# A change to a kernel

A Trainium2 kernel in raw Bass. Each change is traced through the code before it is run; then its result is given, and at the end why.

## The inputs

From the reference program:

~~~python
D_MODEL = 1024
BATCH = 1
SEQ = 1024
DEPTH = 2
N_ATTN_HEADS = 4
QK_NOPE_DIM = 128
QK_ROPE_DIM = 64
QK_HEAD_DIM = QK_NOPE_DIM + QK_ROPE_DIM
V_HEAD_DIM = 128
Q_RANK = 256
KV_RANK = 128
ATTN_WIDTH = N_ATTN_HEADS * V_HEAD_DIM
ROPE_THETA = 10000.0
Q_BLOCK = 128
CONV_CH = 512
CONV_WIDTH = 31
CONV_PAD = CONV_WIDTH // 2
D_MIX = ATTN_WIDTH + CONV_CH
IN_WIDTH = Q_RANK + KV_RANK + QK_ROPE_DIM + 2 * CONV_CH
N_EXPERTS = 16
CAPACITY_FACTOR = 2
EXPERT_FF = 1024
N_MOD = 6
EPS = 1e-6
DEPTH_2 = 1
HG_HEADS = 4
HG_KDIM = 128
HG_VDIM = 128
HG_WIDTH = HG_HEADS * HG_KDIM
CHUNK = 32
LRU_WIDTH = 512
LRU_BLOCKS = 8
LRU_BLOCK_DIM = LRU_WIDTH // LRU_BLOCKS
CONV_WIDTH_2 = 4
LRU_C = 8.0
D_MIX_2 = HG_WIDTH + LRU_WIDTH
D_IN = 4 * HG_WIDTH + 2 * LRU_WIDTH
D_FF = -(-8 * D_MODEL // (3 * 256)) * 256
_drawn_inputs = setup_inputs
def setup_inputs(seed=0):
    out = dict(first_inputs(seed))
    for name, value in second_inputs(seed + 1).items():
        if name != "x":
            out[name + "_2"] = value
    return out
def setup_inputs(seed=0):
    import zlib
    import numpy as np
    out = dict(_drawn_inputs(seed))
    spreads = {}
    factors = {'norm1_g': 4.03,
     'b_ada': 3.274,
     'q_latent_g': 8.0,
     'kv_latent_g': 4.405,
     'q_head_g': 8.0,
     'k_head_g': 8.0,
     'conv_b': 6.992,
     'conv_norm_g': 3.014,
     'conv_norm_b': 8.0,
     'norm2_g': 2.926,
     'mix_norm_w_2': 3.621,
     'hg_norm_w_2': 24.519,
     'lru_ba_2': 47.559,
     'lru_bx_2': 29.464,
     'ffn_norm_w_2': 13.245,
     'final_norm_w_2': 7.475,
     'conv_b_2': 4.688}
    for name, (base, spread) in spreads.items():
        noise = np.random.default_rng([zlib.crc32(name.encode()), seed]).standard_normal(out[name].shape)
        drawn = base * np.exp(spread * noise) if base else spread * noise
        out[name] = __import__('jax').numpy.asarray(drawn.astype(out[name].dtype))
    for name, factor in factors.items():
        out[name] = (out[name] * factor).astype(out[name].dtype)
    return out
~~~

## The kernel

This version passes the check below. Parts that the changes do not touch are left out, as marked.

~~~python
from contextlib import ExitStack, contextmanager
import numpy as np
import concourse.bass as bass
from concourse import mybir
F32 = mybir.dt.float32
F32R = mybir.dt.float32r
I32 = mybir.dt.int32
U32 = mybir.dt.uint32
ALU = mybir.AluOpType
ACT = mybir.ActivationFunctionType
AX = mybir.AxisListType
P = 128
S = 1024
D = 1024
DT = D // P
TB = S // P
HALF = 512
EPS = 1e-6
DEPTH = 2
HEADS = 4
NOPE = 128
ROPE = 64
QK = NOPE + ROPE
VD = 128
Q_RANK = 256
KV_RANK = 128
CONV_CH = 512
CT = CONV_CH // P
TAPS = 31
TAPS_PAD = 32
# ... lines 31 to 37 left out
YW = S + TAPS_PAD
IN_TILES = 12
SCALE = 1.0 / float(np.sqrt(QK))
EXPERTS = 16
# ... lines 42 to 45 left out
RAW = 6
# ... lines 47 to 49 left out
N_MOD = 6
ADA_RING = 8
LATE_RING = 4
LATE_CHUNKS = 4
LO_BUFS = 3
NEXT_RING = 4
CHUNK = 32
# ... lines 57 to 63 left out
FFT = DFF // P
# ... lines 65 to 80 left out
N_LC = _at
# ... lines 82 to 96 left out
    def __init__(self, eng, sem, base=0):
        self.eng, self.sem, self.base, self.n = eng, sem, base, 0
# ... lines 99 to 102 left out
    def wait(self, n=None):
# ... lines 104 to 107 left out
def build(nc, A):
    sem_names = {}
    with ExitStack() as top:
# ... lines 111 to 114 left out
        def sb(name, shape, dt=F32, ctx=top):
            return ctx.enter_context(nc.sbuf_tensor(new_name(name), shape, dt))
        sem_home = [top]
        def sem(name):
            assert name not in sem_names
            sem_names[name] = sem_home[0].enter_context(nc.semaphore(new_name("s_" + name)))
            return sem_names[name]
        @contextmanager
        def own_semaphores():
            before, home = set(sem_names), sem_home[0]
            with ExitStack() as mine:
                sem_home[0] = mine
                yield
                with nc.Block() as block:
                    @block.gpsimd
                    def _(pool):
                        own = sorted(sem_names[name].num for name in sem_names if name not in before)
                        for name in ("ex_gathered", "ex_scattered"):
                            if name in sem_names and name not in before:
                                pool.dma_reset(range(sem_names[name].num, sem_names[name].num + 1))
                        first = 0
                        for at in range(1, len(own) + 1):
                            if at == len(own) or own[at] != own[at - 1] + 1:
                                pool.sem_clear(range(own[first], own[at - 1] + 1))
                                first = at
                for name in set(sem_names) - before:
                    del sem_names[name]
            sem_home[0] = home
        psum = top.enter_context(nc.psum_tensor("psum", [P, 8, HALF], F32))
        def bank(i):
            return psum[:, i, :]
        def banks(i):
            return psum[:, i:i + 2, :].rearrange("p a b -> p (a b)")
# ... lines 148 to 155 left out
        sq_sum = sb("sq_sum", [P, S])
        first_w = sb("first_w", [P, 2, DT, P])
# ... lines 158 to 163 left out
        b_ada = sb("b_ada", [P, DEPTH, N_MOD, DT], F32, first_only)
        c_act = sb("c_act", [P, DT], F32, first_only)
        lcols = sb("lcols", [P, N_LC], F32, first_only)
        def cc(name):
            return const[:, CC[name][0]:CC[name][1]]
        ident, ones = cc("ident"), cc("ones")
# ... lines 170 to 305 left out
        def half_of(n):
            return slice(n * HALF, (n + 1) * HALF)
# ... lines 308 to 333 left out
        def inverse_norms(act, r, out, row, count=D):
# ... lines 335 to 340 left out
        def split_tensors(tag, K, ctx, parts=None):
# ... lines 342 to 347 left out
        def stream_tiles(sp, tiles, w, pairs, between=None):
            for b in range(2):
                sp.wait_ge(w["split"][b], 3)
                sp.dma_start(w["raw"][b][:], tiles(2 + b)).then_inc(w["loaded"][b], 16)
# ... lines 352 to 356 left out
                    sp.dma_start(w["raw"][b][:], tiles(2 * i + b)).then_inc(w["loaded"][b], 16)
# ... lines 358 to 435 left out
        def layer(l):
            with ExitStack() as ctx:
                modl = sb("modl", [P, N_MOD, DT], F32, ctx)
                gain = sb("gain", [P, 2, DT], F32, ctx)
                q_cols = {n: sb(n, [P, HEADS, TB], F32, ctx) for n in ("q_scale", "q_neg")}
                def lc(name):
                    return lcols[:, LC[name][0]:LC[name][1]]
                shift = (modl[:, 0, :], modl[:, 3, :])
                gate = (modl[:, 2, :], modl[:, 5, :])
# ... lines 445 to 475 stand in the diff
                for _ in range(n):
# ... lines 477 to 479 left out
                    acc = mix[:, HEADS + j, :]
                    dve.scalar_tensor_tensor(out=acc, in0=y[:, j, t:t + S], scalar=lc("conv_w")[:, j * TAPS_PAD + t:j * TAPS_PAD + t + 1], in1=acc,
# ... lines 482 to 484 left out
        def project(l, lcols, modl, gain, lc, shift, lat, y, mix, q):
            with ExitStack() as ctx:
# ... lines 487 to 491 left out
                gains, scaled, hi_done, full_done, h_ready, padded = [sem("pr_" + n) for n in (
# ... lines 493 to 500 left out
                with nc.Block() as block:
                    @block.sync
                    def _(sp):
                        tiles = tile_of(A["w_in"])
# ... lines 505 to 516 left out
                    def _(act):
# ... lines 518 to 522 left out
                        for k in range(DT):
# ... lines 524 to 526 left out
                            act.activation(h_hi[:, k, :], h[:, k % 2, :], ACT.Identity, scale=gain[:, 0, k:k + 1],
                                           bias=shift[0][:, k:k + 1]).then_inc(hi_done, 1)
                            act.wait_ge(hi_done, k + 1)
                            act.activation(h[:, k % 2, :], h[:, k % 2, :], ACT.Identity, scale=gain[:, 0, k:k + 1],
                                           bias=shift[0][:, k:k + 1]).then_inc(full_done, 1)
                        for j in range(CT):
                            act.activation(mix[:, HEADS + j, :], zero_row[:], ACT.Identity, scale=1.0,
                                           bias=lc("conv_b")[:, j:j + 1]).then_inc(padded, 1)
# ... lines 535 to 544 left out
                        def root(i, rank):
                            act.wait_ge(lat_summed, i + 1)
                            act.activation(lat_root[:, i, :], lat_sums[:, i * TB:(i + 1) * TB], ACT.Sqrt, bias=EPS,
                                           scale=1.0 / rank).then_inc(lat_rooted, 1)
# ... lines 549 to 719 left out
                            pool.tensor_copy(q["qs_hi"][:, two, :], q_nope[:, two, 0:P]).then_inc(staged[pair], 1)
                            pool.wait_ge(rope_loaded[pair], 64)
                            pool.tensor_copy(q["qs_rope_hi"][:, two, :], q["qs_rope"][:, two, :]).then_inc(staged[pair], 1)
                            pool.wait_ge(staged[pair], 2)
                            pool.tensor_tensor(q["qs_lo"][:, two, :], q_nope[:, two, 0:P], q["qs_hi"][:, two, :].bitcast(F32),
                                               ALU.subtract).then_inc(staged[pair], 1)
                            pool.tensor_tensor(q["qs_rope_lo"][:, two, :], q["qs_rope"][:, two, :], q["qs_rope_hi"][:, two, :].bitcast(F32),
                                               ALU.subtract).then_inc(staged[pair], 1)
# ... lines 728 to 921 left out
        def attend(l, lc, y, mix, q):
            q_nope, q_rope, v = q["q_nope"], q["q_rope"], q["v"]
            k_hi, k_lo, k_parts = q["k_hi"], q["k_lo"], q["k_parts"]
            with ExitStack() as ctx:
# ... lines 926 to 951 left out
                with nc.Block() as block:
# ... lines 953 to 1077 left out
                    def _(dve):
# ... lines 1079 to 1138 left out
                        add_row(CT - 1)
                        normalise(1, g + 3)
                        dve.wait_ge(means, 1)
# ... lines 1142 to 1148 stand in the diff
                mod_acc = [sb(f"lo_mod_acc{i}", [P, D], F32, ctx)[:] for i in range(2)]
                raw = [first_w[:, b, :, :] for b in range(2)] + [sb("lo_raw2", [P, DT, P], F32, ctx)[:]]
# ... lines 1151 to 1153 left out
                names = ("sq", "added", "scaled", "silu", "hi", "lo", "sq_done",
# ... lines 1155 to 1157 left out
                w_in = [sem(f"lo_w_in{b}") for b in range(LO_BUFS)]
# ... lines 1159 to 1162 left out
                def raw_of(n):
                    return raw[n % LO_BUFS] if n else first_out_tile()
                conv_r, r = norm_sems("cn"), norm_sems("lo")
                rows = [mix[:, HEADS + j, :] for j in range(CT)]
                var_bank, sum_bank = 6, 2
                tile_banks = (0, 4, 2)
                tiles = tile_of(A["w_out"])
                assert LATE_RING == HEADS
# ... lines 1171 to 1176 stand in the diff
                assert before_add + sum(tile_steps) == n_steps
                ends = [before_add + sum(tile_steps[:n + 1]) for n in range(DT - 1)]
                with nc.Block() as block:
                    @block.sync
                    def _(sp):
                        def load_tile(n):
                            if n > LO_BUFS:
                                sp.wait_ge(lo_split, n - LO_BUFS + 1)
                            sp.dma_start(raw_of(n), tiles(n + l * DT)).then_inc(w_in[n % LO_BUFS], 16)
                        def load_ada(first, end):
                            for q in range(first, end):
# ... lines 1188 to 1192 left out
                                row = (l * N_MOD + 2 + chunk) * DT + k
                                sp.dma_start(mix[:, q % LATE_RING, :], A["w_ada"][bass.ds(row, 1)].rearrange("a p m -> p (a m)")).then_inc(
# ... lines 1195 to 1200 stand in the diff
                        load_ada(LATE_RING, LATE_RING + before_add)
                        load_tile(2 * LO_BUFS)
# ... lines 1203 to 1211 left out
                    def _(pe):
                        def reduce_mod(c):
                            pe.wait_ge(ada_used, (c + 1) * DT)
                            mod_columns(pe, mod_psum[:, c * DT:(c + 1) * DT], mod_acc[c % 2]).then_inc(reduced, 1)
# ... lines 1216 to 1219 left out
                        for n in range(LO_BUFS):
                            pe.wait_ge(lo_split, n + 1)
                            for k in range(HEADS):
                                pe.wait_ge(lo_done, k + 1)
                                take(n, k)
                                if n == 1 and k == HEADS - 2:
                                    pe.wait_ge(added, CT - 1)
# ... lines 1227 to 1236 left out
                        for n in range(LO_BUFS, DT):
# ... lines 1238 to 1244 left out
                            for c in [c for c in range(1, LATE_CHUNKS) if ends[n - 2] < (c + 1) * DT <= ends[n - 1]]:
                                reduce_mod(c)
                        b = (DT - 1) % LO_BUFS
                        for half in range(2):
# ... lines 1249 to 1254 stand in the diff
                        def low_part(k):
                            dve.wait_ge(hi_done, k + 1)
                            dve.tensor_tensor(mix_lo[:, k, :], mix[:, k, :], mix_hi[:, k, :].bitcast(F32),
# ... lines 1258 to 1267 left out
                        def mod_steps(first, end):
                            for q in range(first, end):
# ... lines 1270 to 1273 left out
                                elif chunk >= 2:
                                    dve.wait_ge(reduced, chunk - 1)
                                mod_product(dve, mod_acc[chunk % 2], mix[:, q % LATE_RING, :], k).then_inc(ada_used, 1)
                        def add_square(n):
# ... lines 1278 to 1280 left out
                            dve.tensor_tensor(sq_sum[:], sq[:, 0, :] if n == 1 else sq_sum[:], sq[:, n % 2, :], ALU.add).then_inc(x_sq_added, 1)
# ... lines 1282 to 1292 left out
                        for j in range(CT):
                            dve.tensor_tensor(rows[j], rows[j], acc[:], ALU.mult).then_inc(scaled, 1)
# ... lines 1295 to 1301 left out
                        dve.wait_ge(reduced, 1)
                        dve.tensor_tensor(gate, mod_psum[:, 0:DT], b_ada[:, bass.ds(l, 1), 2, :].rearrange("p l j -> p (l j)"),
                                          ALU.add).then_inc(mods_done, 1)
                        dve.wait_ge(mods_done, 1)
                        for n in range(DT - 1):
# ... lines 1307 to 1309 left out
                            first = ends[n - 1] if n else before_add
# ... lines 1311 to 1318 left out
                            mod_steps(first + 1, ends[n])
                        n, last_banks = DT - 1, tile_banks[(DT - 1) % LO_BUFS]
                        for half in range(2):
                            at = half_of(half)
# ... lines 1323 to 1331 stand in the diff
                            b = n % LO_BUFS
                            if n:
                                act.wait_ge(w_in[b], 16 * (n // LO_BUFS + min(b, 1)))
                            if n >= LO_BUFS:
                                act.wait_ge(w_used, n - LO_BUFS + 1)
                            act.copy(w_hi[b][:], raw_of(n)).then_inc(hi_split, 1)
                        def square(j):
                            if j >= 2:
                                act.wait_ge(added, max(1, j - 2))
                            act.activation(sq[:, j % 2, :], rows[j], ACT.Square).then_inc(sq_done, 1)
                        act.copy(mix_hi[:, 0, :], mix[:, 0, :]).then_inc(hi_done, 1)
                        split_high(0)
                        square(0)
                        for k in range(1, HEADS):
                            act.copy(mix_hi[:, k, :], mix[:, k, :]).then_inc(hi_done, 1)
# ... lines 1347 to 1353 left out
                        for j in range(CT):
                            act.wait_ge(scaled, j + 1)
                            act.activation(rows[j], rows[j], ACT.Silu, scale=lc("conv_g")[:, j:j + 1],
                                           bias=lc("conv_nb")[:, j:j + 1]).then_inc(silu, 1)
                            act.wait_ge(silu, j + 1)
                            act.copy(mix_hi[:, HEADS + j, :], rows[j]).then_inc(hi_done, 1)
# ... lines 1360 to 1368 left out
                        for half in range(2):
# ... lines 1370 to 1376 stand in the diff
                token = sb("slot_token", [P, EXPERTS], F32, ctx)
                with ExitStack() as running:
                    raw = raw + [sb(f"ex_raw{i}", [P, 4, HALF], F32, running)[:] for i in range(len(raw), RAW - 1)]
                    raw.append(first_w[:].rearrange("p b k m -> p (b k m)").rearrange("p (a n) -> p a n", n=HALF))
                    hi, lo = ([sb(f"ex_{n}{i}", [P, 4, HALF], F32R, running) for i in range(SPLIT_EARLY)] for n in ("hi", "lo"))
# ... lines 1382 to 1389 stand in the diff
            sp.wait_ge(w_lo, 1)
# ... lines 1391 to 1408 stand in the diff
                assert CAP == P and S // 2 == HALF
                halves = sb("rt_halves", [P, TB // 2, 2, EXPERTS], F32, ctx)
                def quadrant(q):
                    return slice(q * 2 * EXPERTS, (q + 1) * 2 * EXPERTS)
                assert 4 * 2 * EXPERTS == P
                states = sq_sum[:, 0:HALF]
                per_quadrant = CAP // 4
                best, place = (sq_sum[:, HALF + n * per_quadrant:HALF + (n + 1) * per_quadrant] for n in range(2))
                place = place.bitcast(U32)
                best_row, place_row = (sq_sum[quadrant(0), HALF + n * CAP:HALF + (n + 1) * CAP] for n in range(1, 3))
# ... lines 1419 to 1421 left out
                def best_steps(r):
# ... lines 1423 to 1444 stand in the diff
                    return slice(row, row + 1)
# ... lines 1446 to 1452 stand in the diff
                                    sp.wait_ge(ada_used, q - NEXT_RING + 1)
                                row = nxt * N_MOD * DT + q
                                sp.dma_start(ada[q % NEXT_RING][:], A["w_ada"][bass.ds(row, 1)].rearrange("a p m -> p (a m)")).then_inc(
# ... lines 1456 to 1459 left out
                        for j in range(RAW):
                            if j not in WITH_MIX:
                                load_piece(sp, raw[j], 0, j).then_inc(loaded[j], 16)
                        load_ada(NEXT_RING, NEXT_RING + 2)
                        for t in range(TB):
                            sp.wait_ge(row_copied[t % 2], t // 2 + 1)
                            sp.dma_start(h2_rows[t * P:(t + 1) * P, :], rows[:, t % 2, :]).then_inc(rows_out[t % 2], 16)
                            load_ada(NEXT_RING + 2 + 2 * t, NEXT_RING + 4 + 2 * t)
                        for b in range(2):
# ... lines 1469 to 1485 stand in the diff
                        for blk in range(TB):
                            b = blk % 2
# ... lines 1488 to 1494 stand in the diff
                                for half in range(2):
# ... lines 1496 to 1518 stand in the diff
                                [P, TB // 2, EXPERTS]), ALU.mult).then_inc(aff_done, 1)
                        dve.wait_ge(aff_copied, 1)
# ... lines 1521 to 1533 left out
                        first, take = (pick[:, i, :] for i in range(2))
                        dve.tensor_tensor(slot_gate[:], chosen[:, 1, 0, :], flip_psum[:, 1, 1, :], ALU.max).then_inc(slots_done, 1)
# ... lines 1536 to 1540 left out
                        dve.tensor_copy(slots[:], token[:]).then_inc(slots_done, 1)
# ... lines 1542 to 1552 left out
                    def _(pe):
                        def mod_row_step(q):
                            c, k = divmod(q, DT)
                            pe.wait_ge(ada_in[q % NEXT_RING], 16 * (q // NEXT_RING + 1))
                            for half in range(2):
# ... lines 1558 to 1573 stand in the diff
                        pe.wait_ge(aff_done, 2)
                        for b in range(TB // 2):
# ... lines 1576 to 1581 stand in the diff
                                pe.wait_ge(row_copied[b], blk // 2)
                            for k in range(DT):
                                mm = pe.transpose(banks(2 + 4 * b)[:, k * P:(k + 1) * P], h[:, k, blk * P:(blk + 1) * P], ident)
# ... lines 1585 to 1591 left out
                        pe.transpose(back_psum[:, 2 * EXPERTS:4 * EXPERTS], best_row, both).then_inc(back, 1)
# ... lines 1593 to 1595 left out
                        if n_rows:
                            pe.wait_ge(row_taken, 4)
                            for j in range(DT // 2):
                                mm = pe.transpose(psum[:, cols_bank, j * P:(j + 1) * P], mod_rows[:, j * P:(j + 1) * P], ident)
                            mm.then_inc(mod_turned, 1)
        def expert_pieces(l):
            def load(sp, buf, e, j):
# ... lines 1603 to 1609 stand in the diff
                          for n, early in (("hi", hi), ("lo", lo)))
                xe = sb("xe", [P, D], F32, ctx)
                xe_hi, xe_lo = (sb("xe_" + n, [P, DT, P], F32R, ctx) for n in ("hi", "lo"))
# ... lines 1613 to 1635 left out
                turn_bank = (0, 1)
                hid_bank = (4, 5)
                silu_table = sb("silu_table", [P, 1], F32, ctx)
                def in_bank(i):
                    return bank(i).rearrange("p (k m) -> p k m", m=P)
                def four(b):
                    return slice(4 * b, 4 * b + 4)
                with nc.Block() as block:
# ... lines 1644 to 1775 left out
                    def _(act):
                        def split_hi(e, j):
# ... lines 1778 to 1780 left out
                                act.wait_ge(w_used, n - PARTS + 1)
                            act.copy(hi[j % PARTS][:], raw[j % RAW][:]).then_inc(w_hi, 1)
# ... lines 1783 to 1789 stand in the diff
                        def silu(e, f):
                            act.wait_ge(w_used, PIECES * e + 4 * f + 2)
                            act.activation(act_g[:, f, :], bank(2 * f), ACT.Silu).then_inc(silu_done, 1)
                        def output(e):
                            act.wait_ge(w_used, PIECES * e + PIECES)
                            act.wait_ge(ye_free, e + 1)
                            for o in range(2):
                                act.activation(ye[:, o * HALF:(o + 1) * HALF], bank(6 + o), ACT.Copy,
                                               scale=slot_gate[:, bass.ds(e, 1)]).then_inc(ye_done, 1)
                        def expert(e, more):
                            act.activation(silu_table[:], slot_gate[:, 0:1], ACT.Silu).then_inc(table_set, 1)
# ... lines 1801 to 1821 left out
                        act.wait_ge(w_used, PIECES * EXPERTS)
                        for o in range(2):
                            act.activation(last_hi[:, o * HALF:(o + 1) * HALF], bank(6 + o), ACT.Copy,
                                           scale=slot_gate[:, last:last + 1]).then_inc(last_hi_done, 1)
# ... lines 1826 to 1832 left out
                        for half in range(2):
                            act.wait_ge(x_added, DT + half)
                            act.activation(sq[:, (DT - 1) % 2, half_of(half)], x[:, DT - 1, half_of(half)], ACT.Square).then_inc(sq_done, 1)
                        inverse_norms(act, r, norm_bank, sq_sum)
                    @block.vector
                    def _(dve):
                        def split_lo(e, j):
                            dve.wait_ge(w_hi, PIECES * e + j + 1)
                            dve.tensor_tensor(lo[j % PARTS][:], raw[j % RAW][:], hi[j % PARTS][:].bitcast(F32), ALU.subtract).then_inc(w_lo, 1)
# ... lines 1842 to 1849 stand in the diff
                            dve.tensor_tensor(hid[:, f, :], act_g[:, f, :], bank(2 * f + 1), ALU.mult).then_inc(hid_done, 1)
                        def hidden_lo(e, f):
                            dve.wait_ge(hid_hi_done, 2 * e + f + 1)
                            dve.tensor_tensor(hid_lo[:, four(f), :], in_bank(hid_bank[f]), hid_hi[:, four(f), :].bitcast(F32),
# ... lines 1854 to 1876 left out
                        dve.tensor_scalar(onehot[:], token_row[:], token[:, last:last + 1], None, ALU.is_equal).then_inc(hot, 1)
# ... lines 1878 to 1901 left out
        def second(out):
            def s2(name):
                return scols[:, SC[name][0]:SC[name][1]]
            with ExitStack() as outer:
                parts = {n: [sb(f"w2_{n}{b}", [P, DT, P], F32R, outer) for b in range(2)] for n in ("hi", "lo")}
                with ExitStack() as ctx:
                    mix = sb("mix2", [P, DT, S], F32, ctx)
# ... lines 1909 to 1958 left out
                        tiles = tile_of(A["w_in"])
# ... lines 1960 to 2584 left out
                            sp.dma_start(so["raw"][b][:], tile_of(A["w_gate_up"])(b)).then_inc(next_in[b], 16)
# ... lines 2586 to 3188 left out
    def cols(v, rows=P):
# ... lines 3190 to 3209 left out
    w_in, layer_cols, w_uq, w_uk, w_uv = [], [], [], [], []
# ... lines 3211 to 3215 left out
        latents = [w[:, Q_RANK:o2], rope, rope, w[:, :Q_RANK]]
# ... lines 3217 to 3263 left out
        "w_in": np.concatenate(w_in + [tiles(w2_tiled)]), "w_uq": np.ascontiguousarray(np.stack(w_uq)), "w_uk": np.ascontiguousarray(np.stack(w_uk)),
# ... lines 3265 to 3282 left out
~~~

## The check

Each version is built for the chip and then run in the instruction-level simulator with its race detector on. The run must end, and the outputs must be finite and agree with the reference within bounds. A version can fail by a data race, a semaphore race, a deadlock, NaN or inf, wrong values, a read of memory that it has not written, or a refusal by the build. The simulator fills memory that was never written with NaN and refuses most reads of bytes that still belong to an earlier tile. The race detector takes semaphore waits and drains, with what follows from them, as order. Queue order serves between TensorE's matmuls and transposes, except in the row-tile case below; on another engine it does not order a compute instruction's write after an earlier compute instruction's read, whatever the distance. It also counts as data races, when nothing orders them, two engines on one PSUM bank and 32-partition quadrant, reads included; two matmuls from different row tiles of one tiling mode into one bank and quadrant; and two Pool instructions in which different Q7 cores both read or both write the same 16 partitions, the cores being counted from each operand's start partition. A wait on an engine's compute instruction covers its earlier compute instructions. Most reads of SBUF or PSUM bytes last written under another tensor's name are refused, padding included.

## Change 1, to the kernel above

~~~diff
--- before.py
+++ after.py
@@ -445,31 +445,33 @@
                 mix = sb("mix", [P, DT, S], F32, ctx)
                 assert CT == HEADS == 4
                 raw = [mix[:, row:row + 2, :].rearrange("p a (b n) -> p (a b) n", n=HALF) for row in (HEADS, HEADS + 2, 0, 2)]
-                with ExitStack() as mixing:
-                    mixing.enter_context(own_semaphores())
-                    with ExitStack() as before:
-                        y = sb("y", [P, CT, YW], F32, before)
-                        latents = before.enter_context(ExitStack())
-                        lat = sb("lat", [P, 4, S], F32, latents)
-                        first_flat = first_w[:].rearrange("p b k m -> p (b k m)")
-                        q_weights = {"w_uq": first_flat[:, 0:12 * P], "w_k": first_flat[:, 12 * P:16 * P]}
-                        project(l, lcols, modl, gain, lc, shift, lat, y, mix, q_weights)
-                        latents.close()
-                        q = {"k_hi": sb("k_hi", [P, HEADS, S], F32R, before)}
-                        q.update({n: sb(n, s, F32, before) for n, s in (
-                            ("q_nope", [P, HEADS, S]), ("q_rope", [P, HEADS // 2, S]), ("v", [P, TB, HEADS * VD]))})
-                        q.update(q_cols)
-                        q.update(q_weights)
-                        with ExitStack() as whole:
-                            q.update({n: sb(n, [P, HEADS, S], F32, whole) for n in ("k_nope", "k_rope")})
-                        q.update({n: sb(n, [P, HEADS, S], F32R, before) for n in ("k_lo", "k_parts")})
-                        q.update({n: sb(n, [P, HEADS, P], F32R, before) for n in ("qs_hi", "qs_lo", "qs_rope_hi", "qs_rope_lo")})
-                        q["qs_rope"] = sb("qs_rope", [P, HEADS, P], F32, before)
-                        heads(l, lc, lat, q, y, mix)
-                        attend(l, lc, y, mix, q)
-                    conv_norm_and_mix(l, lc, mix, gate[0], modl, raw)
-                with own_semaphores():
-                    experts_part(l, lc, modl, gain, shift[1], gate[1], raw)
+                with ExitStack() as routing:
+                    with ExitStack() as mixing:
+                        mixing.enter_context(own_semaphores())
+                        with ExitStack() as before:
+                            y = sb("y", [P, CT, YW], F32, before)
+                            latents = before.enter_context(ExitStack())
+                            lat = sb("lat", [P, 4, S], F32, latents)
+                            first_flat = first_w[:].rearrange("p b k m -> p (b k m)")
+                            q_weights = {"w_uq": first_flat[:, 0:12 * P], "w_k": first_flat[:, 12 * P:16 * P]}
+                            project(l, lcols, modl, gain, lc, shift, lat, y, mix, q_weights)
+                            latents.close()
+                            q = {"k_hi": sb("k_hi", [P, HEADS, S], F32R, before)}
+                            q.update({n: sb(n, s, F32, before) for n, s in (
+                                ("q_nope", [P, HEADS, S]), ("q_rope", [P, HEADS // 2, S]), ("v", [P, TB, HEADS * VD]))})
+                            q.update(q_cols)
+                            q.update(q_weights)
+                            with ExitStack() as whole:
+                                q.update({n: sb(n, [P, HEADS, S], F32, whole) for n in ("k_nope", "k_rope")})
+                            q.update({n: sb(n, [P, HEADS, S], F32R, before) for n in ("k_lo", "k_parts")})
+                            q.update({n: sb(n, [P, HEADS, P], F32R, before) for n in ("qs_hi", "qs_lo", "qs_rope_hi", "qs_rope_lo")})
+                            q["qs_rope"] = sb("qs_rope", [P, HEADS, P], F32, before)
+                            heads(l, lc, lat, q, y, mix)
+                            attend(l, lc, y, mix, q)
+                        router = {n: sb("rt_" + n, [P, DT, EXPERTS], F32, routing) for n in ("w_r", "w_gained")}
+                        conv_norm_and_mix(l, lc, mix, gate[0], modl, raw, gain, router)
+                    with own_semaphores():
+                        experts_part(l, lc, modl, gain, shift[1], gate[1], raw, router)
         def conv_taps(dve, lc, y, mix, step, done):
             at = [done]
             def more(n):
@@ -1142,7 +1144,7 @@
                         for j in range(CT):
                             dve.scalar_tensor_tensor(out=rows[j], in0=banks(2 * mean_slot), scalar=-1.0 / CONV_CH, in1=rows[j],
                                                      op0=ALU.mult, op1=ALU.add).then_inc(centred, 1)
-        def conv_norm_and_mix(l, lc, mix, gate, modl, pieces_raw):
+        def conv_norm_and_mix(l, lc, mix, gate, modl, pieces_raw, gain, router):
             with ExitStack() as ctx:
                 sq = sb("cn_sq", [P, 2, S], F32, ctx)
                 acc = sb("cn_acc", [P, S], F32, ctx)
@@ -1171,6 +1173,7 @@
                 mod_psum = psum[:, 7, 0:LATE_CHUNKS * DT]
                 ada_in = [sem(f"lo_ada_in{i}") for i in range(LATE_RING)]
                 ada_used, reduced, mods_done = sem("lo_ada_used"), sem("lo_reduced"), sem("lo_mods_done")
+                router_in, router_gained = sem("lo_router_in"), sem("lo_router_gained")
                 n_steps = LATE_CHUNKS * DT
                 before_add = DT
                 tile_steps = [1, 1, 1, 5, 5, 5, 6]
@@ -1195,6 +1198,8 @@
                                     ada_in[q % LATE_RING], 16)
                         for n in range(1, LO_BUFS):
                             load_tile(n)
+                        sp.dma_start(router["w_r"][:], A["w_router"][bass.ds(l, 1)].rearrange("a (k p) e -> p (a k) e", p=P)).then_inc(
+                            router_in, 16)
                         load_ada(0, LATE_RING)
                         for n in range(LO_BUFS, 2 * LO_BUFS):
                             load_tile(n)
@@ -1249,6 +1254,7 @@
                             half_products(pe, tile_banks[b] + half, half, [(w_hi[b][:, k, :], w_lo[b][:, k, :], mix_hi[:, k, :], mix_lo[:, k, :])
                                                                             for k in range(DT)]).then_inc(w_used, 1)
                         last_row_sums(pe, r, sum_bank, sq[:, (DT - 1) % 2, :], x_sq_done, x_sq_added)
+                        pe.wait_ge(mods_done, 2)
                         reduce_mod(LATE_CHUNKS - 1)
                     @block.vector
                     def _(dve):
@@ -1323,9 +1329,19 @@
                             dve.wait_ge(w_used, DT + half)
                             dve.scalar_tensor_tensor(out=x[:, n, at], in0=bank(last_banks + half), scalar=gate[:, n:n + 1],
                                                      in1=x[:, n, at], op0=ALU.mult, op1=ALU.add).then_inc(x_added, 1)
+                        dve.wait_ge(reduced, LATE_CHUNKS - 1)
+                        dve.tensor_tensor(modl[:, 3:5, :], mod_psum[:, DT:3 * DT].rearrange("p (n j) -> p n j", j=DT),
+                                          b_ada[:, bass.ds(l, 1), 3:5, :].rearrange("p l n j -> p (l n) j"), ALU.add).then_inc(mods_done, 1)
+                        dve.wait_ge(mods_done, 2)
+                        dve.scalar_tensor_tensor(out=gain[:, 1, :], in0=modl[:, 4, :], scalar=1.0, in1=lc("norm2"),
+                                                 op0=ALU.add, op1=ALU.mult).then_inc(router_gained, 1)
+                        dve.wait_ge(router_in, 16)
+                        dve.wait_ge(router_gained, 1)
+                        dve.tensor_tensor(router["w_gained"][:], router["w_r"][:], gain[:, 1, :].unsqueeze(2).to_broadcast([P, DT, EXPERTS]),
+                                          ALU.mult).then_inc(router_gained, 1)
                         dve.wait_ge(reduced, LATE_CHUNKS)
-                        dve.tensor_tensor(modl[:, 3:N_MOD, :], mod_psum[:, DT:4 * DT].rearrange("p (n j) -> p n j", j=DT),
-                                          b_ada[:, bass.ds(l, 1), 3:N_MOD, :].rearrange("p l n j -> p (l n) j"), ALU.add).then_inc(mods_done, 1)
+                        dve.tensor_tensor(modl[:, 5, :], mod_psum[:, 3 * DT:4 * DT], b_ada[:, bass.ds(l, 1), 5, :].rearrange("p l j -> p (l j)"),
+                                          ALU.add).then_inc(mods_done, 1)
                     @block.scalar
                     def _(act):
                         def split_high(n):
@@ -1370,7 +1386,7 @@
                             act.wait_ge(x_added, DT + half)
                             act.activation(sq[:, (DT - 1) % 2, half_of(half)], x[:, DT - 1, half_of(half)], ACT.Square).then_inc(x_sq_done, 1)
                         inverse_norms(act, r, sum_bank, sq_sum)
-        def experts_part(l, lc, modl, gain, shift, gate, raw):
+        def experts_part(l, lc, modl, gain, shift, gate, raw, router):
             with ExitStack() as ctx:
                 slots = sb("slots", [P, EXPERTS], U32, ctx)
                 slot_gate = sb("slot_gate", [P, EXPERTS], F32, ctx)
@@ -1382,8 +1398,8 @@
                     loaded = [sem(f"ex_loaded{i}") for i in range(RAW)]
                     w_hi, w_lo = sem("ex_w_hi"), sem("ex_w_lo")
                     pieces = (expert_pieces(l), raw, hi, lo, loaded, w_hi, w_lo)
-                    route(l, lc, modl, gain, shift, slots, slot_gate, token, pieces)
-                    run_experts(l, slots, slot_gate, token, gate, pieces)
+                    route(l, gain, shift, slots, slot_gate, token, pieces, router)
+                    run_experts(l, slots, slot_gate, token, gate, shift, pieces)
         def load_ahead(sp, e, j, pieces):
             load_piece, raw, _, _, loaded, _, w_lo = pieces
             split = sp.snap(sp.to_reg(PIECES * e + j + 1))
@@ -1391,18 +1407,21 @@
             sp.wait_ge(w_lo, split)
             ahead = j + RAW
             load_piece(sp, raw[j % RAW], e + ahead // PIECES, ahead % PIECES).then_inc(loaded[j % RAW], 16)
-        def route(l, lc, modl, gain, shift, slots, slot_gate, token, pieces):
+        def route(l, gain, shift, slots, slot_gate, token, pieces, router):
             load_piece, raw, hi, lo, loaded, w_hi, w_lo = pieces
             with ExitStack() as ctx:
                 h = sb("rt_h", [P, DT, S], F32, ctx)
                 rows = sb("rt_rows", [P, 2, D], F32, ctx)
-                w_r = sb("w_r", [P, DT, EXPERTS], F32, ctx)
+                w_r, w_gained = router["w_r"], router["w_gained"]
                 ada = [sb(f"rt_ada{i}", [P, D], F32, ctx) for i in range(NEXT_RING)]
                 mod_rows = ada[0][:, 0:HALF]
                 nxt = l + 1
                 n_rows = 2 * DT if nxt < DEPTH else 0
-                logit_rows = [slice(32 * half, 32 * half + EXPERTS) for half in range(2)]
-                both_logits = slice(0, 32 + EXPERTS)
+                def logit_rows(odd, half):
+                    row = 32 * (2 * odd + half)
+                    return slice(row, row + EXPERTS)
+                all_logits = slice(0, 96 + EXPERTS)
+                rstd_cols = sb("rt_rstd_cols", [P, TB], F32, ctx)
                 logit = sq_sum[:, 0:HALF]
                 aff = sb("aff", [P, TB, EXPERTS], F32, ctx)
                 stat = sb("rt_stat", [P, 3, TB], F32, ctx)
@@ -1423,22 +1442,23 @@
                     return 2 * r + r // 4 + 1
                 chosen = sb("chosen", [P, 2, 2, EXPERTS], F32, ctx)
                 pick = sb("rt_pick", [P, 2, EXPERTS], F32, ctx)
-                gains = sem("rt_gains")
-                names = ("w_in", "scaled", "h_ready", "logits", "logit_copied", "turned", "soft", "exp_done", "aff_done",
+                names = ("rstd_turned", "rstd_copied", "shifted", "h_ready", "logits", "logit_copied", "turned", "soft", "exp_done", "aff_done",
                          "aff_turned", "aff_copied", "step", "place_done", "back", "chosen", "flipped", "slots_done")
-                (w_in, scaled, h_ready, logits, logit_copied, turned, soft, exp_done, aff_done, aff_turned, aff_copied, step,
+                (rstd_turned, rstd_copied, shifted, h_ready, logits, logit_copied, turned, soft, exp_done, aff_done, aff_turned, aff_copied, step,
                  place_done, back, chosen_done, flipped, slots_done) = [sem("rt_" + n) for n in names]
                 row_turned = [sem(f"rt_row_turned{b}") for b in range(2)]
                 row_copied = [sem(f"rt_row_copied{b}") for b in range(2)]
                 rows_out = [sem(f"rt_rows_out{b}") for b in range(2)]
+                stat_done = sem("rt_stat_done")
                 ada_in = [sem(f"rt_ada_in{i}") for i in range(NEXT_RING)]
                 ada_used, row_taken, mod_turned, mod_done = [sem("rt_" + n) for n in (
                     "ada_used", "mod_row_taken", "mod_turned", "mod_done")]
                 mod_bank, cols_bank, back_psum = 5, 1, psum[:, 0, 0:4 * EXPERTS]
                 flip_psum = psum[:, 4, 0:4 * EXPERTS].rearrange("p (a b e) -> p a b e", a=2, b=2)
-                turned_logits = psum[:, 4, 0:HALF // 2].rearrange("p (b x) -> p b x", b=TB // 2)
-                soft_psum = psum[:, 4, 0:HALF // 2].rearrange("p (b h z e) -> p h b z e", b=TB // 2, h=2, e=EXPERTS)[:, :, :, 0, :]
-                by_half = lambda t: t.rearrange("p (h b) -> p h b", h=2)
+                turned_logits = psum[:, 4, :].rearrange("p (b x) -> p b x", b=TB // 2)
+                even_logits, odd_logits = (psum[:, 4, :].rearrange("p (b r h z e) -> p r h b z e", b=TB // 2, r=2, h=2, e=EXPERTS)[
+                    :, odd, :, :, 0, :] for odd in range(2))
+                bias_psum, rstd_psum = psum[:, 6, 0:EXPERTS], psum[:, 1, 0:TB]
                 aff_halves = aff[:].rearrange("p (h b) e -> p h b e", h=2)
                 def mod_row(c, half):
                     row = 32 * (2 * c + half)
@@ -1446,7 +1466,6 @@
                 with nc.Block() as block:
                     @block.sync
                     def _(sp):
-                        sp.dma_start(w_r[:], A["w_router"][bass.ds(l, 1)].rearrange("a (k p) e -> p (a k) e", p=P)).then_inc(w_in, 16)
                         def load_ada(first, end):
                             for q in range(min(first, n_rows), min(end, n_rows)):
                                 if q >= NEXT_RING:
@@ -1469,17 +1488,20 @@
                             sp.wait_ge(rows_out[b], 16 * TB // 2)
                     @block.scalar
                     def _(act):
-                        act.wait_ge(gains, 2)
-                        for k in range(DT):
-                            act.wait_ge(scaled, k + 1)
-                            act.activation(h[:, k, :], h[:, k, :], ACT.Identity, scale=gain[:, 1, k:k + 1],
-                                           bias=shift[:, k:k + 1]).then_inc(h_ready, 1)
+                        def gained(first, end):
+                            for k in range(first, end):
+                                act.activation(h[:, k, :], x[:, k, :], ACT.Copy, scale=gain[:, 1, k:k + 1]).then_inc(h_ready, 1)
+                        gained(0, 4)
                         act.wait_ge(logits, 1)
-                        act.copy(logit[logit_rows[0], :], bank(0)[logit_rows[0], :]).then_inc(logit_copied, 1)
-                        act.wait_ge(soft, 2)
+                        act.copy(logit[all_logits, :], bank(0)[all_logits, :]).then_inc(logit_copied, 1)
+                        gained(4, 5)
+                        act.wait_ge(soft, 5)
                         act.activation(aff[:], aff[:], ACT.Exp).then_inc(exp_done, 1)
+                        gained(5, 6)
                         act.wait_ge(aff_turned, 1)
                         act.copy(states[quadrant(0), :], bank(0)[0:2 * EXPERTS, :]).then_inc(aff_copied, 1)
+                        gained(6, DT)
+                        act.wait_ge(rstd_copied, 1)
                         for j in range(SPLIT_EARLY):
                             act.wait_ge(loaded[j], 16)
                             act.copy(hi[j][:], raw[j][:]).then_inc(w_hi, 1)
@@ -1488,7 +1510,7 @@
                             act.wait_ge(row_turned[b], blk // 2 + 1)
                             if blk >= 2:
                                 act.wait_ge(rows_out[b], 16 * (blk // 2))
-                            act.copy(rows[:, b, :], banks(2 + 4 * b)).then_inc(row_copied[b], 1)
+                            act.activation(rows[:, b, :], banks(2 + 4 * b), ACT.Copy, scale=rstd_cols[:, blk:blk + 1]).then_inc(row_copied[b], 1)
                         if n_rows:
                             act.wait_ge(ada_used, n_rows)
                             for c in range(2):
@@ -1496,23 +1518,27 @@
                                     act.copy(mod_rows[mod_row(c, half), :], bank(mod_bank)[mod_row(c, half), :]).then_inc(row_taken, 1)
                     @block.vector
                     def _(dve):
-                        dve.tensor_scalar(gain[:, 1, :], modl[:, 4, :], 1.0, None, ALU.add).then_inc(gains, 1)
-                        dve.wait_ge(gains, 1)
-                        dve.tensor_tensor(gain[:, 1, :], gain[:, 1, :], lc("norm2"), ALU.mult).then_inc(gains, 1)
-                        for k in range(DT):
-                            dve.tensor_tensor(h[:, k, :], x[:, k, :], sq_sum[:], ALU.mult).then_inc(scaled, 1)
-                        dve.wait_ge(logits, 1)
-                        dve.tensor_copy(logit[logit_rows[1], :], bank(1)[logit_rows[1], :]).then_inc(logit_copied, 1)
+                        dve.wait_ge(rstd_turned, 1)
+                        dve.tensor_copy(rstd_cols[:], rstd_psum).then_inc(rstd_copied, 1)
                         dve.wait_ge(turned, 1)
-                        dve.tensor_reduce(by_half(stat[:, 0, :]), soft_psum, AX.X, ALU.max).then_inc(soft, 1)
+                        dve.tensor_copy(aff_halves, even_logits).then_inc(soft, 1)
                         dve.wait_ge(soft, 1)
-                        dve.tensor_tensor(aff_halves, soft_psum, by_half(stat[:, 0, :]).unsqueeze(3).to_broadcast(
-                            [P, 2, TB // 2, EXPERTS]), ALU.subtract).then_inc(soft, 1)
+                        dve.tensor_tensor(aff_halves, odd_logits, aff_halves, ALU.add).then_inc(soft, 1)
+                        dve.wait_ge(soft, 2)
+                        dve.wait_ge(rstd_copied, 1)
+                        dve.tensor_tensor(aff[:], aff[:], rstd_cols[:].unsqueeze(2).to_broadcast([P, TB, EXPERTS]), ALU.mult).then_inc(soft, 1)
+                        dve.wait_ge(soft, 3)
+                        dve.wait_ge(shifted, 1)
+                        dve.tensor_tensor(aff[:], aff[:], bias_psum.unsqueeze(1).to_broadcast([P, TB, EXPERTS]), ALU.add).then_inc(soft, 1)
+                        dve.wait_ge(soft, 4)
+                        dve.tensor_reduce(stat[:, 0, :], aff[:], AX.X, ALU.max).then_inc(stat_done, 1)
+                        dve.wait_ge(stat_done, 1)
+                        dve.tensor_tensor(aff[:], aff[:], stat[:, 0, :].unsqueeze(2).to_broadcast([P, TB, EXPERTS]), ALU.subtract).then_inc(soft, 1)
                         dve.wait_ge(exp_done, 1)
-                        dve.tensor_reduce(stat[:, 1, :], aff[:], AX.X, ALU.add).then_inc(soft, 1)
-                        dve.wait_ge(soft, 3)
-                        dve.reciprocal(stat[:, 2, :], stat[:, 1, :]).then_inc(soft, 1)
-                        dve.wait_ge(soft, 4)
+                        dve.tensor_reduce(stat[:, 1, :], aff[:], AX.X, ALU.add).then_inc(stat_done, 1)
+                        dve.wait_ge(stat_done, 2)
+                        dve.reciprocal(stat[:, 2, :], stat[:, 1, :]).then_inc(stat_done, 1)
+                        dve.wait_ge(stat_done, 3)
                         for half in range(2):
                             blocks = slice(half * TB // 2, (half + 1) * TB // 2)
                             dve.tensor_tensor(halves[:, :, half, :], aff[:, blocks, :], stat[:, 2, blocks].unsqueeze(2).to_broadcast(
@@ -1558,16 +1584,21 @@
                                 mm = pe.matmul(bank(mod_bank)[mod_row(c, half), :], c_act[:, k:k + 1],
                                                ada[q % NEXT_RING][:, half_of(half)], start=k == 0, stop=k == DT - 1)
                             mm.then_inc(ada_used, 1)
-                        pe.wait_ge(w_in, 16)
+                        for b in range(TB):
+                            mm = pe.transpose(rstd_psum[:, b:b + 1], sq_sum[0:1, b * P:(b + 1) * P], ident[0:1, 0:1])
+                        mm.then_inc(rstd_turned, 1)
+                        for k in range(0, DT, 2):
+                            for odd in range(2):
+                                for half in range(2):
+                                    mm = pe.matmul(bank(0)[logit_rows(odd, half), :], w_gained[:, k + odd, :], x[:, k + odd, half_of(half)],
+                                                   start=k == 0, stop=k == DT - 2)
+                        mm.then_inc(logits, 1)
                         for k in range(DT):
-                            pe.wait_ge(h_ready, k + 1)
-                            for half in range(2):
-                                mm = pe.matmul(bank(half)[logit_rows[half], :], w_r[:, k, :], h[:, k, half_of(half)],
-                                               start=k == 0, stop=k == DT - 1)
-                        mm.then_inc(logits, 1)
-                        pe.wait_ge(logit_copied, 2)
+                            mm = pe.matmul(bias_psum, shift[:, k:k + 1].to_broadcast([P, P]), w_r[:, k, :], start=k == 0, stop=k == DT - 1)
+                        mm.then_inc(shifted, 1)
+                        pe.wait_ge(logit_copied, 1)
                         for b in range(TB // 2):
-                            mm = pe.transpose(turned_logits[:, b, both_logits], logit[both_logits, b * P:(b + 1) * P], ident[both_logits, both_logits])
+                            mm = pe.transpose(turned_logits[:, b, all_logits], logit[all_logits, b * P:(b + 1) * P], ident[all_logits, all_logits])
                         mm.then_inc(turned, 1)
                         for q in range(min(2, n_rows)):
                             mod_row_step(q)
@@ -1576,6 +1607,7 @@
                             mm = pe.transpose(bank(0)[0:2 * EXPERTS, b * P:(b + 1) * P], halves[:, b, :, :].rearrange("p h e -> p (h e)"),
                                               ident)
                         mm.then_inc(aff_turned, 1)
+                        pe.wait_ge(h_ready, DT)
                         for blk in range(TB):
                             b = blk % 2
                             if blk >= 2:
@@ -1603,7 +1635,7 @@
                 one = A["w_experts"][bass.ds((l * EXPERTS + e) * PIECES + j, 1), :, :]
                 return sp.dma_start(buf[:], one.rearrange("a p (k n) -> p (a k) n", n=HALF))
             return load
-        def run_experts(l, slots, slot_gate, token, gate, pieces):
+        def run_experts(l, slots, slot_gate, token, gate, shift, pieces):
             _, raw, hi, lo, loaded, w_hi, w_lo = pieces
             with ExitStack() as ctx:
                 hi, lo = (early + [sb(f"ex_{n}{i}", [P, 4, HALF], F32R, ctx) for i in range(SPLIT_EARLY, PARTS)]
@@ -1783,7 +1815,10 @@
                         def rows_hi(e):
                             for b in range(2):
                                 act.wait_ge(xe_turned, 2 * e + b + 1)
-                                act.copy(xe_hi[:, four(b), :], in_bank(turn_bank[b])).then_inc(xe_hi_done, 1)
+                                for k in range(4):
+                                    hi_part = act.activation(xe_hi[:, 4 * b + k, :], in_bank(turn_bank[b])[:, k, :], ACT.Identity, scale=1.0,
+                                                             bias=shift[:, 4 * b + k:4 * b + k + 1])
+                                hi_part.then_inc(xe_hi_done, 1)
                         def hidden_hi(e, f):
                             act.wait_ge(hid_turned, 2 * e + f + 1)
                             act.copy(hid_hi[:, four(f), :], in_bank(hid_bank[f])).then_inc(hid_hi_done, 1)
@@ -1842,8 +1877,12 @@
                         def rows_lo(e):
                             for b in range(2):
                                 dve.wait_ge(xe_hi_done, 2 * e + b + 1)
-                                dve.tensor_tensor(xe_lo[:, four(b), :], in_bank(turn_bank[b]), xe_hi[:, four(b), :].bitcast(F32),
-                                                  ALU.subtract).then_inc(xe_lo_done, 1)
+                                for k in range(4):
+                                    at = 4 * b + k
+                                    lo_part = dve.scalar_tensor_tensor(out=xe_lo[:, at, :], in0=in_bank(turn_bank[b])[:, k, :],
+                                                                       scalar=shift[:, at:at + 1], in1=xe_hi[:, at, :].bitcast(F32),
+                                                                       op0=ALU.add, op1=ALU.subtract)
+                                lo_part.then_inc(xe_lo_done, 1)
                         def hidden(e, f):
                             dve.wait_ge(silu_done, 2 * e + f + 1)
                             dve.wait_ge(w_used, PIECES * e + 4 * f + 4)
~~~

### Trace

1. Hunks in order.
- layer: new `routing` stack; `rt_w_r`, `rt_w_gained` [128, 8, 16] F32 allocated before `conv_norm_and_mix`.
- conv_norm_and_mix: new arguments; semaphores `lo_router_in`, `lo_router_gained`.
- SP: the `w_r` DMA moves here.
- PE: `pe.wait_ge(mods_done, 2)` before the last `reduce_mod`.
- DVE: the `modl` update splits into rows 3:5 and row 5; `gain[:, 1, :]` and `w_gained` are computed here; bank 7.
- experts_part, route: signatures; four `logit_rows` in bank 0, `all_logits` = 0:112, `rstd_cols`, `stat_done`; `turned_logits` fills bank 4, `bias_psum` bank 6, `rstd_psum` bank 1.
- route ACT: `h = x * gain`, one logit copy, rows scaled by `rstd_cols`.
- route DVE: new softmax chain.
- route PE: rstd transposes, logits from `x`, bias matmul, `h_ready` wait.
- run_experts: `shift` added in `rows_hi` and `rows_lo`.

2. Allocation order. The two router tensors are entered into `routing` after `before` closes, while `mixing` holds only semaphores. SBUF releases stay last-in first-out. Each tensor takes 8·16·4 = 512 bytes per partition; the old `w_r` leaves route and `rstd_cols` adds 32 bytes. The total cannot be formed. `w_r` is written by the DMA and read after `dve.wait_ge(router_in, 16)`; `w_gained` is written once under its own name before route's block.

3. Bank 7 in conv_norm_and_mix. `mods_done` reaches 1 at the gate add, 2 at rows 3:5, 3 at row 5. Does PE write bank 7 while DVE reads columns 8:24? `pe.wait_ge(mods_done, 2)` holds `reduce_mod(3)` until that read completes. Is there a cycle? DVE needs `reduced` ≥ 3. Sum check: 8 + (1+1+1+5+5+5+6) = 32 = n_steps; ends = [9, 10, 11, 16, 21, 26, 32]. At n=4, ends[2]=11 < 16 ≤ 16 gives c=1; n=5 gives none; n=6, 21 < 24 ≤ 26 gives c=2. Both come before the new PE wait, so `reduced` reaches 3 and DVE proceeds. The earlier `w_used` waits are met by `half_products`, also ahead of that wait. No deadlock.

4. Gain chain. `dve.wait_ge(mods_done, 2)` orders the read of `modl[:, 4, :]`; `dve.wait_ge(router_gained, 1)` orders the read of `gain`. (modl + 1)·norm2 equals the two removed instructions. The removed `gains`, `scaled` and `w_in` waits guarded data now produced in the previous block.

5. Logit matmuls. logit_rows(0,0)=0:16, (0,1)=32:48, (1,0)=64:80, (1,1)=96:112, all in bank 0, each in its own quadrant, all K=128 from partition 0, so one row tile. k=0 starts all four groups; k=2, 4 accumulate; k=6 stops. The Trainium skill, "PSUM — Partial Sum Buffer", states that the first matmul of a group clears the written-bits of the bank only on the quadrants it writes, so the four groups leave each other intact. Even rows sum k=0,2,4,6, odd rows k=1,3,5,7.

6. The copy of the logits. `act.copy(logit[all_logits, :], bank(0)[all_logits, :])` reads partitions 0 to 111, all 512 columns. The matmuls write 0:16, 32:48, 64:80, 96:112. The gaps 16:32, 48:64, 80:96 are not written here. Are they unwritten memory? There is a single tensor `psum`, and `tile_banks = (0, 4, 2)` puts tile 0 and tile 3 of the output projection in `banks(0)`, with 128-column weights, so all 128 partitions of banks 0 and 1 hold finite values under the same name. The read is of written bytes. The destination `sq_sum[0:112, 0:512]` is also what the rstd transposes read (`sq_sum[0:1, ...]`). Those precede the logit matmuls on PE, and `act.wait_ge(logits, 1)` covers the earlier PE instructions. The old DVE readers of `sq_sum` are gone, so that write has no other rival.

7. Rstd transposes. Input [1, 128], identity [1, 1], output [128, 1] fp32 at columns 0 to 7 of bank 1, offsets 0, 4, … 28 bytes, aligned. All eight start at SBUF partition 0, one row tile. Column b holds tokens b·128 + p. Row 0 carries every token's value, since the removed `x * sq_sum` product used the same row on each partition. DVE copies after `rstd_turned`; PE is then in bank 0, a different bank. Bank 1 is written again by the `cols_bank` transposes after `pe.wait_ge(row_taken, 4)`; ACT raises `row_taken` after `act.wait_ge(rstd_copied, 1)`, which closes it.

8. Turned logits. Bank 4 holds 4 blocks of 128 columns, 112 written each. The view has 4·2·2·2·16 = 512; column in block = r·64 + h·32 + z·16 + e, and z=0 gives 0, 32, 64, 96, matching 32·(2·odd + half). The largest column read is 111. Stale gap rows land in z=1 columns, finite and unread. `aff_halves` block h·4 + b is token (h·4+b)·128 + p, matching `rstd_cols`. The access pattern has three free dims, as `soft_psum` had, and each DVE op has one PSUM input.

9. Softmax counts. `soft`: 1 copy, 2 add, 3 rstd, 4 bias, 5 subtract; ACT waits 5. `stat_done`: 1 max, 2 sum, 3 reciprocal. Each read waits on its writer, and each semaphore has one incrementing engine. Logit = rstd·(x·gain·w) + shift·w, equal to the old h·w.

10. Bias matmul, bank 6. The stationary operand is `shift[:, k:k + 1].to_broadcast([P, P])`: dim 0 steps one row, column step 0, fp32 like `w_r`. The Trainium skill does not say whether a zero column step is refused for an fp32 stationary operand; this stays an open risk. Output [128, 16] holds the same row on each partition. Bank 6 is rewritten at blk=1 (`banks(6)`). That transpose follows `pe.wait_ge(aff_done, 2)`, and `aff_done` comes from DVE instructions later than the bias read, so the read is complete.

11. `h_ready`. ACT issues 4+1+1+2 = 8 writes. Cycle test: ACT waits `logits` (PE, no prior wait), `soft` 5 (needs `turned`, needs `logit_copied`), `aff_turned` (needs `aff_done`, needs `exp_done`); PE waits `h_ready` 8 only after `aff_turned`. The chain runs forward. A Copy with a pointer scale appears already with `slot_gate`; the Trainium skill, "ScalarE: Activation LUTs", allows per-partition scale operands. Row blk is scaled by column blk, for blk 0, 3, 7 alike. The write to `states` follows `aff_turned`, after the PE reads of `logit`.

12. Experts. `h2_rows` now lacks the shift; after the transpose features lie on partitions, and tile 4b+k gets `shift` column 4b+k, 0 to 7. hi = round(psum + shift), lo = (psum + shift) − hi. The increment sits on the fourth instruction and covers the first three; counts stay 2 per expert. DVE reads the bank only after `xe_hi_done`, so ACT's reads of it in the same `rows_hi` are complete by then. Other readers of `h2_rows` and the waits that free `xe_hi` are in lines left out.

13. Weighing. No certain fault appears. The riskiest new access is the ACT copy over `sq_sum[0:112]` against the PE rstd reads, closed by `act.wait_ge(logits, 1)`; next is bank 7, closed by `pe.wait_ge(mods_done, 2)`. A refusal of the broadcast weights or K=1 transposes remains possible. The forecast is a pass.

Verdict before the run: it passes the check (chance of passing: 70 in 100).

### Result

The version passed the check. It also gave the right result on a Trainium2 chip.

## Why change 1 passed

A near version failed with a data race:

~~~text
PsumBankConflict: PSUM bank conflict (core 0): PE WRITE(psum) and the earlier DVE READ(psum) both use PSUM bank 7, partitions 0-31, and nothing orders them: the earlier instruction is DVE instruction #419 and engine PE is only synchronized with DVE instructions through #418.
Prior Instruction I-3328 : DVE TensorTensor wait:S[s_lo_reduced]>=3 out=[dt.float32@modl_set+24:[[48, 128], [1, 16]]] in=[dt.float32@psum_set+3592:[[4096, 128], [1, 16]], dt.float32@b_ada_set+24:[[96, 128], [1, 16]]] op=AluOpType.add  update:S[s_lo_mods_done]++1
[cut]
~~~

From that version to this one:

~~~diff
--- before.py
+++ after.py
@@ -1255,4 +1255,5 @@
                                                                             for k in range(DT)]).then_inc(w_used, 1)
                         last_row_sums(pe, r, sum_bank, sq[:, (DT - 1) % 2, :], x_sq_done, x_sq_added)
+                        pe.wait_ge(mods_done, 2)
                         reduce_mod(LATE_CHUNKS - 1)
                     @block.vector
@@ -1458,5 +1459,5 @@
                 even_logits, odd_logits = (psum[:, 4, :].rearrange("p (b r h z e) -> p r h b z e", b=TB // 2, r=2, h=2, e=EXPERTS)[
                     :, odd, :, :, 0, :] for odd in range(2))
-                bias_psum, rstd_psum = psum[:, 1, 0:EXPERTS], psum[:, 1, EXPERTS:EXPERTS + TB]
+                bias_psum, rstd_psum = psum[:, 6, 0:EXPERTS], psum[:, 1, 0:TB]
                 aff_halves = aff[:].rearrange("p (h b) e -> p h b e", h=2)
                 def mod_row(c, half):
~~~

The weakest place is PSUM bank 7 in `conv_norm_and_mix`. In the kernel before the change, one DVE add read `mod_psum[:, DT:4 * DT]` after `dve.wait_ge(reduced, LATE_CHUNKS)`, so every PE write to that bank had finished.

The change reads columns 8:24 early, after `dve.wait_ge(reduced, LATE_CHUNKS - 1)`, while `reduce_mod(LATE_CHUNKS - 1)` still has to write columns 24:32. The columns are disjoint. The Trainium skill, "PSUM — Partial Sum Buffer", states that two engines on one bank and quadrant collide even at different addresses, and the message applies the same rule.

`pe.wait_ge(mods_done, 2)` keeps it right. The gate add raises `mods_done` to 1 and the early add raises it to 2, so PE enters bank 7 only after that read completes. No cycle forms, because the add needs only three reductions and the wait holds back the fourth.

The near version lacked this wait; its other difference, `bias_psum` in bank 1, does not touch bank 7. Its message names I-3328, waiting on `s_lo_reduced` >= 3 and reading `psum_set+3592` (7·512 + 8) for 16 elements into `modl_set+24`: the early add, DVE #419, with PE synchronized only through #418. The PE instruction is cut from the message; it is likely the last `reduce_mod`, whose own wait `ada_used` covers only earlier DVE work.

The trace in hindsight. Step 3 decided it: it asked whether PE writes bank 7 during the read of columns 8:24 and closed that with `pe.wait_ge(mods_done, 2)`. One sentence of step 4 is false in part: the removed `scaled` wait guarded `h` after the `x * sq_sum` product, which route's block no longer forms; ACT now reads `x` itself.

Step 3 skipped the last trip. At n=7 the printed condition gives 26 < 32 ≤ 32, so c=3, ahead of the new wait. Whatever stops that trip, and `reduce_mod(0)`, lie in left-out lines, which step 3 did not flag. Step 6 rested on the left-out `take` for bank 0's gap rows; step 12 flagged its own gap. Step 13 ranked bank 7 second, though it is the risk a run shows.

The build and the chip run settle the doubts on the broadcast stationary operand and the one-partition transposes, for these shapes.

To carry over. When a PSUM read is moved ahead of the last matmul into the same bank, find a wait that holds that matmul until the read completes, even where the columns are disjoint, and check that the read does not depend on the held matmul.
